# A change to a kernel

A Trainium2 kernel in raw Bass. Each change is traced through the code before it is run; then its result is given, and at the end why.

## The inputs

From the reference program:

~~~python
D_MODEL = 1024
BATCH = 1
SEQ = 512
DEPTH = 1
A_GROUPS = 4
A_GROUP_DIM = 128
A_WIDTH = A_GROUPS * A_GROUP_DIM
CHUNK = 128
N_HEADS = 4
HEAD_DIM = 128
B_WIDTH = N_HEADS * HEAD_DIM
KV_LATENT = 256
ROT_DIM = HEAD_DIM // 4
IDX_HEADS = 4
IDX_DIM = 64
IDX_ROT = IDX_DIM // 4
TOPK_MAX = 256
Q_BLOCK = 128
ROPE_THETA = 500000.0
N_BRANCHES = 2
PEER_HEADS = 8
PEER_KEY_DIM = 256
PEER_HALF = PEER_KEY_DIM // 2
N_KEYS = 128
N_EXPERTS = N_KEYS * N_KEYS
PEER_TOPK = 16
PEER_BLOCK = 128
EPS = 1e-6
SPLITS = (A_WIDTH, A_WIDTH, B_WIDTH, KV_LATENT, IDX_HEADS * IDX_DIM, IDX_DIM, IDX_HEADS, N_BRANCHES * D_MODEL)
IN_WIDTH = sum(SPLITS)
SPLIT_OFFSETS = tuple(int(o) for o in np.cumsum(SPLITS)[:-1])
D_MIX = D_MODEL
NEG = -1e30
FORCE = 1e6
F_FLOOR = 1e-30
NSA_HEADS = 8
NSA_KV_GROUPS = 2
NSA_HD = 64
CMP_LEN = 32
CMP_STRIDE = 16
CMP_HID = 256
SEL_BLOCK = 64
SEL_TOPK = 16
SEL_QBLOCK = 32
WINDOW = 512
WIN_QBLOCK = 128
HG_HEADS = 4
HG_DK = 128
HG_DV = 128
HG_CHUNK = 64
def setup_inputs(seed=0):
    out = dict(first_inputs(seed))
    for name, value in second_inputs(seed + 1).items():
        if name != "x":
            out[name + "_2"] = value
    return out
def setup_inputs(seed=0):
    import zlib
    import numpy as np
    out = dict(_drawn_inputs(seed))
    spreads = {}
    factors = {'norm1_g': 2.828,
     'v_norm_g': 7.087,
     'v_norm_b': 7.105,
     'kv_norm_g': 8.0,
     'q_norm_g': 8.0,
     'k_norm_g': 8.0,
     'norm2_g': 15.238,
     'ffn1_norm_2': 6.747,
     'mix_norm_2': 4.979,
     'cmp_pos_k_2': 200.0,
     'cmp_pos_v_2': 200.0,
     'hgrn_out_norm_2': 25.679,
     'ffn2_norm_2': 25.129,
     'final_norm_2': 21.615}
    for name, (base, spread) in spreads.items():
        noise = np.random.default_rng([zlib.crc32(name.encode()), seed]).standard_normal(out[name].shape)
        drawn = base * np.exp(spread * noise) if base else spread * noise
        out[name] = __import__('jax').numpy.asarray(drawn.astype(out[name].dtype))
    for name, factor in factors.items():
        out[name] = (out[name] * factor).astype(out[name].dtype)
    return out
~~~

## The kernel

This version passes the check below. Parts that the changes do not touch are left out, as marked.

~~~python
from contextlib import ExitStack
import concourse.bass as bass
from concourse import mybir
from concourse.alu_op_type import AluOpType as ALU
ACT = mybir.ActivationFunctionType
AX = mybir.AxisListType
F32 = mybir.dt.float32
F32R = mybir.dt.float32r
I32 = mybir.dt.int32
U32 = mybir.dt.uint32
P = 128
SEQ = 512
D = 1024
KC = D // P
EPS = 1e-6
D_FF = 2752
PANEL = KC * P
RING = 4
SPARSE = 128
# ... lines 20 to 32 left out
class Semaphores:
    def __init__(self):
        self.managers, self.ended, self.zeroed = {}, [], []
    def take(self, nc, name):
        manager = nc.semaphore(name)
        taken = manager.__enter__()
# ... lines 39 to 80 left out
class Gains:
# ... lines 82 to 88 left out
    def of(self, name):
        n = self.names.index(name)
        return self.tile[:, n, :], self.landed[min(n, 1)], 16 * (max(1, len(self.names) - 1) if n else 1)
class Plain:
    def __init__(self, c, name, hT, gain, hi, lo, ahead):
        self.hT, self.hi, self.lo, self.ahead = hT, hi, lo, ahead
        self.gain, self.gain_landed, self.gain_count = gain
        self.high, self.split = self.sems = [c.sem(f"{name}_plain_high"), c.sem(f"{name}_plain_split")]
    def wait_gain(self, eng):
        eng.wait_ge(self.gain_landed, self.gain_count)
    def high_part(self, act, kc):
        act.activation(self.hi[:, kc, :], self.hT[:, kc, :], ACT.Copy, scale=self.gain[:, kc:kc + 1]
                       ).then_inc(self.high, 1)
    def scaled_part(self, act, kc, scaled):
        act.activation(scaled, self.hT[:, kc, :], ACT.Copy, scale=self.gain[:, kc:kc + 1])
    def low_of_scaled(self, pool, kc, scaled):
        pool.wait_ge(self.high, kc + 1)
        pool.tensor_tensor(self.lo[:, kc, :], scaled, self.hi[:, kc, :].bitcast(F32), ALU.subtract
                           ).then_inc(self.split, 1)
    def low_part(self, eng, kc):
        eng.wait_ge(self.high, kc + 1)
        eng.scalar_tensor_tensor(self.lo[:, kc, :], self.hT[:, kc, :], self.gain[:, kc:kc + 1],
                                 self.hi[:, kc, :].bitcast(F32), ALU.mult, ALU.subtract).then_inc(self.split, 1)
# ... lines 112 to 149 left out
    def __init__(self, c, name, hT, gain, sum_ps, sq, xn, stat, rstd=None):
        self.hT, self.sum_ps, self.sq, self.xn = hT, sum_ps, sq, xn
# ... lines 152 to 195 left out
def ffn_stage(nc, first, name, hT, plain, up_w, down_w, norm_g, then_load=None, final=None, spare=None, then_plain=None):
    R = 3
    x_hi, x_lo = plain.hi, plain.lo
    n_up, n_hid = up_w.shape[0] - 1, up_w.shape[0] // 2
# ... lines 200 to 202 left out
    with ExitStack() as ctx:
# ... lines 204 to 216 left out
        HALF = SEQ // 2
# ... lines 218 to 226 left out
        if final is not None:
# ... lines 228 to 238 left out
            (squared, pool_added, vector_added, summed, mean, root, inverse, spread_done, spread_copied, times_gain,
             normed, pool_normed, stored, const) = final_sems = [
# ... lines 241 to 264 left out
        with nc.Block(no_gpsimd_drain=then_plain is not None) as block:
            @block.sync
            def _(sp):
# ... lines 268 to 287 left out
                if final is not None:
                    for half in range(2):
                        tokens = slice(half * HALF, (half + 1) * HALF)
                        for f in (0, 2, 4, 6):
# ... lines 292 to 295 left out
                            sp.dma_start(final[1][:, f:f + 2, tokens], hT[:, f:f + 2, tokens]).then_inc(stored, 16)
                    sp.wait_ge(stored, 16 * KC)
            @block.gpsimd
            def _(pool):
                norm.gpsimd(pool)
                if final is not None:
                    pool.memset(ident[:], 0.0).then_inc(const, 1)
                    pool.wait_ge(const, 1)
                    pool.affine_select(out=ident[:], in_=ident[:], compare_op=ALU.not_equal, fill=1.0, base=0,
                                       pattern=[[-1, P]], channel_multiplier=1).then_inc(const, 1)
                    for half in range(2):
                        tokens = slice(half * HALF, (half + 1) * HALF)
                        for f in range(1, 4):
# ... lines 309 to 311 left out
                            pool.tensor_tensor(squares[0][:, tokens], squares[0][:, tokens], squares[f][:, tokens],
                                               ALU.add).then_inc(pool_added, 1)
                    for half in range(2):
                        tokens = slice(half * HALF, (half + 1) * HALF)
                        pool.wait_ge(spread_copied, half + 1)
                        for i, f in enumerate(POOL_NORMED):
                            pool.wait_ge(times_gain, 2 * half + i + 1)
                            pool.tensor_tensor(hT[:, f, tokens], hT[:, f, tokens], squares[1][:, tokens], ALU.mult
                                               ).then_inc(pool_normed, 1)
                if then_plain is not None:
# ... lines 322 to 324 left out
            @block.scalar
            def _(act):
                panel0.high_part(act)
# ... lines 328 to 334 stand in the diff
                norm.scalar_root(act)
                high_part(act, 3)
                for j in range(n_hid):
# ... lines 338 to 349 left out
                if then_plain is not None:
# ... lines 351 to 356 left out
                if final is not None:
                    def square(half, f):
                        tokens = slice(half * HALF, (half + 1) * HALF)
# ... lines 360 to 362 left out
                        act.activation(squares[f][:, tokens], hT[:, f, tokens], ACT.Square).then_inc(squared, 1)
                    def scale(half):
                        tokens = slice(half * HALF, (half + 1) * HALF)
                        act.wait_ge(squared, KC * half + KC)
                        for f in POOL_NORMED:
                            act.mul(hT[:, f, tokens], hT[:, f, tokens], last_gain[:, f:f + 1]).then_inc(times_gain, 1)
# ... lines 369 to 372 left out
                    def copy_spread(half):
                        tokens = slice(half * HALF, (half + 1) * HALF)
                        act.wait_ge(spread_done, 2 * half + 2)
                        act.copy(squares[1][:, tokens], pool_spreads[half][:, tokens]).then_inc(spread_copied, 1)
# ... lines 377 to 391 left out
            def _(dve):
                norm.wait_gain(dve)
# ... lines 394 to 400 stand in the diff
                norm.vector_inverse(dve)
                low_part(dve, 3)
                for j in range(n_hid):
# ... lines 404 to 413 left out
                    dve.wait_ge(used, min(2 * j + 2, n_up))
# ... lines 415 to 435 left out
                else:
                    def evict(half, f):
                        tokens = slice(half * HALF, (half + 1) * HALF)
# ... lines 439 to 441 left out
                    def add_squares(half, f):
                        tokens = slice(half * HALF, (half + 1) * HALF)
# ... lines 444 to 454 left out
                    def normalize(half, part):
                        tokens = slice(half * HALF, (half + 1) * HALF)
                        dve.wait_ge(spread_done, 2 * half + 1)
                        for f in part:
                            dve.scalar_tensor_tensor(hT[:, f, tokens], hT[:, f, tokens], last_gain[:, f:f + 1],
                                                     spreads[half][:, tokens], ALU.mult, ALU.mult).then_inc(normed, 1)
# ... lines 461 to 481 left out
            def _(pe):
                def up(k):
                    j = k // 2
                    if j >= 2:
                        pe.wait_ge(gate_scaled if k % 2 == 0 else up_scaled, j - 1)
                    if k:
                        pe.wait_ge(split, k + 1)
                    for kc in range(KC):
                        if k == 0:
                            panel0.wait_low(pe, kc)
                            if kc >= plain.ahead:
                                pe.wait_ge(plain.split, kc + 1)
                        cols = slice(kc * P, (kc + 1) * P)
                        w_hi, w_lo = panel0.parts(kc) if k == 0 else (hi[:, k % R, cols], lo[:, k % R, cols])
                        last = three_products(pe, u_ps[j % 2][k % 2][:], w_hi, w_lo,
                                              x_hi[:, kc, :], x_lo[:, kc, :], kc == 0, kc == KC - 1)
                    last.then_inc(used, 1)
# ... lines 499 to 508 left out
                def spread_roots(half):
                    pe.wait_ge(inverse, half + 1)
                    pe.wait_ge(const, 2)
# ... lines 512 to 517 left out
                def last_panels(half):
                    tokens = slice(0, SEQ) if half is None else slice(half * HALF, (half + 1) * HALF)
                    for f in range(KC):
# ... lines 521 to 524 left out
                        three_products(pe, banks[f][:, tokens], hi[:, k % R, cols], lo[:, k % R, cols],
                                       g_hi[:, j, tokens], g_lo[:, j, tokens], False, False, skip=True)
                        k, j = n_all - 1, LAST
                        pe.matmul(banks[f][:, tokens], hi[:, k % R, cols], g_hi[:, j, tokens], start=False, stop=False,
                                  skip_group_check=True)
                        pe.matmul(banks[f][:, tokens], hi[:, k % R, cols], g_lo[:, j, tokens], start=False, stop=True,
                                  skip_group_check=True).then_inc(y_done, 1)
                        if half and f == SUMS_AFTER:
                            pe.wait_ge(evicted, KC + 1)
# ... lines 534 to 541 stand in the diff
                    pe.wait_ge(split, k + 1)
                    pe.wait_ge(hid_split, j + 1)
                    if j >= LAST - 1:
# ... lines 545 to 552 left out
                if final is None:
# ... lines 554 to 564 left out
class PanelStream:
    def __init__(self, c, name, w, x_hi, x_lo, result, function, ring=None):
        self.w, self.x_hi, self.x_lo, self.result, self.n = w, x_hi, x_lo, result, w.shape[0]
# ... lines 568 to 601 left out
    def wait_stored(self, eng, n):
        for s in range(2):
            eng.wait_ge(self.stored[s], 16 + 16 * ((n + 1 - s) // 2))
# ... lines 605 to 617 left out
    def start_low(self, eng):
        eng.sem_inc(self.split, RING)
# ... lines 620 to 633 left out
    def low(self, eng, g, k):
        s = k % RING
        eng.wait_ge(self.high, g * RING + (k + 1))
        eng.tensor_tensor(self.lo[:, s, :], self.raw[s], self.hi[:, s, :].bitcast(F32), ALU.subtract
                          ).then_inc(self.split, 1)
    def tensor(self, pe, g, k, part=slice(0, KC)):
# ... lines 640 to 643 left out
        for kc in range(part.start, part.stop):
# ... lines 645 to 649 left out
class Attention:
    TURNED, WEIGHED, STORED = 2, 3, 4
    def __init__(self, c, name, units, ident, banks=2, pairs=False):
        self.pairs = pairs
# ... lines 654 to 704 left out
    def scalar(self, act, beside=None):
        n = len(self.units)
        for i in range(n + self.TURNED):
            if i >= self.TURNED:
# ... lines 709 to 713 left out
                act.copy(self.probsT[:, j % 2, :w], self.t_ps[j % self.banks][:, :w]).then_inc(self.copied, 1)
            if i < n:
                w = self.units[i]["width"]
                act.wait_ge(self.shifted, i + 1)
                if i >= 2:
                    act.wait_ge(self.turned, i - 1)
# ... lines 720 to 724 left out
    def tensor(self, pe, beside=None, between=None):
        n = len(self.units)
        for i in range(n + self.WEIGHED):
# ... lines 728 to 740 left out
            if self.TURNED <= i < n + self.TURNED:
                j = i - self.TURNED
                pe.wait_ge(self.exped, j + 1)
                if j >= self.banks:
                    pe.wait_ge(self.copied, j - self.banks + 1)
# ... lines 746 to 748 left out
                last.then_inc(self.turned, 1)
            if beside is not None:
                beside(i)
            if i >= self.WEIGHED:
                j = i - self.WEIGHED
                u = self.units[j]
                pe.wait_ge(self.copied, j + 1)
                if j >= 2:
                    pe.wait_ge(self.stored, j - 1)
                blocks = u["width"] // P
# ... lines 759 to 762 left out
def norm_and_project(nc, first, name, hT, x_hi, x_lo, gain, w, dst, plain, then_load=None, x_landed=None, ring=None,
                     lent=None, halves=False):
    n = w.shape[0] - (1 if halves else 0)
    R, BANKS = RING, 6
    with ExitStack() as ctx:
# ... lines 768 to 780 left out
        high, split, product, taken = named = [c.sem(f"{name}_{x}") for x in ("high", "split", "product", "taken")]
# ... lines 782 to 796 left out
        with nc.Block() as block:
            @block.sync
            def _(sp):
# ... lines 800 to 812 left out
                if then_load is not None:
# ... lines 814 to 816 left out
            def _(pool):
                norm.gpsimd(pool)
                if lent is not None:
# ... lines 820 to 822 left out
            def _(act):
                norm.wait_gain(act)
                panel0.high_part(act)
                for kc in range(plain.ahead, KC):
# ... lines 827 to 833 stand in the diff
                high_part(act, 3)
                high_part(act, 4)
                norm.scalar_root(act)
                for k in range(n):
                    if k + 5 < n:
                        high_part(act, k + 5)
                    if k < KC:
                        act.wait_ge(norm.xn_ready, k + 1)
                        act.copy(x_hi[:, k, :], norm.xn[:, k % 2, :]).then_inc(norm.x_high, 1)
                if lent is not None:
# ... lines 844 to 846 left out
            @block.vector
            def _(dve):
                norm.wait_gain(dve)
# ... lines 850 to 856 stand in the diff
                low_part(dve, 3)
                low_part(dve, 4)
                norm.vector_inverse(dve)
                def x_low(kc):
                    dve.wait_ge(norm.x_high, kc + 1)
                    dve.tensor_tensor(x_lo[:, kc, :], norm.xn[:, kc % 2, :], x_hi[:, kc, :].bitcast(F32),
                                      ALU.subtract).then_inc(norm.x_split, 1)
                for k in range(n):
                    dve.wait_ge(product, k + 1)
                    dve.tensor_tensor(dst[:, k, :], ps[k % BANKS][:], norm.rstd, ALU.mult
                                      ).then_inc(taken, 1)
# ... lines 868 to 878 left out
            def _(pe):
                for k in range(n):
                    if k:
                        pe.wait_ge(split, k + 1)
                    if k >= BANKS:
                        pe.wait_ge(taken, k - BANKS + 1)
                    for kc in range(KC):
# ... lines 886 to 889 left out
                        cols = slice(kc * P, (kc + 1) * P)
                        w_hi, w_lo = panel0.parts(kc) if k == 0 else (hi[k % R][:, cols], lo[k % R][:, cols])
# ... lines 892 to 898 stand in the diff
    n, R, BANKS = w.shape[0], RING, 4
    with ExitStack() as ctx:
# ... lines 901 to 906 left out
        high, split, product, taken = named = [c.sem(f"{name}_{x}") for x in ("high", "split", "product", "taken")]
# ... lines 908 to 910 left out
        with nc.Block() as block:
# ... lines 912 to 920 left out
            def _(act):
                def plain_high(k):
                    act.wait_ge(taken, k + 1)
# ... lines 924 to 937 left out
            def _(dve):
# ... lines 939 to 945 left out
                for k in range(n):
# ... lines 947 to 953 left out
                    dve.tensor_tensor(hT[:, k, :], hT[:, k, :], ps[k % BANKS][:], ALU.add).then_inc(taken, 1)
            @block.tensor
            def _(pe):
                for k in range(n):
                    if k:
                        pe.wait_ge(split, k + 1)
                    if k >= BANKS:
                        pe.wait_ge(taken, k - BANKS + 1)
# ... lines 962 to 982 left out
class Smalls:
# ... lines 984 to 988 left out
        self.gains = c.sb("m1_gains", [P, 4])
# ... lines 990 to 996 left out
    def load(self, sp, d):
# ... lines 998 to 1001 left out
        sp.dma_start(self.gains[:], d["gains"]).then_inc(self.landed, 16)
# ... lines 1003 to 1008 left out
class Gates:
    def __init__(self, c, first, w, x_hi, x_lo, out, result):
        self.first, self.turn = first, first.loads + 1
        self.w, self.x_hi, self.x_lo, self.out, self.result, self.n = w, x_hi, x_lo, out, result, w.shape[0]
# ... lines 1013 to 1040 left out
    def part(self, pe, ps, k, kc):
# ... lines 1042 to 1058 left out
def prepare_and_select(nc, smalls, gs, gs_stored, proj, kT, vv, wi, ident, select, ya_hi, ya_lo):
    with ExitStack() as ctx:
        c = Chip(nc, ctx)
        ones = c.sb("m1_ones", [P, P])
        wsT, bs, vg, vb, gains = smalls.wsT, smalls.bs, smalls.vg, smalls.vb, smalls.gains
        wuk, wuv, rot, inv, posi = smalls.wuk, smalls.wuv, smalls.rot, smalls.inv, smalls.posi
        pos = c.sb("m1_pos", [P, SEQ])
# ... lines 1066 to 1080 left out
        turned = c.sb("m1_turned", [P, SEQ])
# ... lines 1082 to 1085 left out
        S = {x: c.sem(f"m1_{x}") for x in (
            "const", "twice", "masked", "gelu", "vt", "ln_var", "ln_sd", "vnorm", "seq", "sq", "job", "took", "ms", "root", "rstd",
            "half", "angle", "sines", "normed", "off", "centred", "gated", "low", "z", "relu", "added", "causal", "scored", "copied")}
# ... lines 1089 to 1102 left out
        with nc.Block() as block:
# ... lines 1104 to 1226 left out
            def _(dve):
# ... lines 1228 to 1293 left out
                def gated(g):
# ... lines 1295 to 1537 left out
def attend_selected(nc, first, proj, kT, vv, select, ident, yb_hi, yb_lo, then_load):
    with ExitStack() as ctx:
# ... lines 1540 to 1549 left out
        turned, high, low = named = [c.sem(f"yb_{x}") for x in ("turned", "high", "low")]
        TURN_AT = {N_HEADS * t + 8: t for t in range(TILES - 1)}
        LAST = TILES - 1
        def place(x, t):
# ... lines 1554 to 1603 left out
def merge_and_project(nc, first, w_merge, gates, w_o, hT, then_load, ya_hi, ya_lo, yb_hi, yb_lo, m_hi, m_lo, plain):
    n_all, R, G, BANKS = 2 * KC, RING, 3, 4
    POOL_LOWS = KC + 2
    with ExitStack() as ctx:
# ... lines 1608 to 1617 left out
        S = {x: c.sem(f"mg_{x}") for x in ("high", "split0", "early_split", "pool_split", "late_split", "product", "gated", "a", "b",
                                           "merged", "m_high", "m_split", "taken")}
# ... lines 1620 to 1632 left out
        with nc.Block() as block:
# ... lines 1634 to 1649 left out
            def _(act):
# ... lines 1651 to 1655 left out
                def gated(n):
# ... lines 1657 to 1708 left out
                    dve.tensor_tensor(hT[:, f, :], hT[:, f, :], ps[f % BANKS][:], ALU.add).then_inc(S["taken"], 1)
# ... lines 1710 to 1773 left out
PEER_HEADS = 8
N_KEYS = 128
PEER_TOPK = 16
HALVES = 2 * PEER_HEADS
SLOTS = PEER_HEADS * PEER_TOPK
EARLY_CHUNKS = (56, 72)
def route_tokens(nc, stream, units, qT, keys, keys_landed, iota, packed, chosen, parted):
    with ExitStack() as ctx:
# ... lines 1782 to 1791 left out
        place = c.sb("rt_place", [P, PEER_HEADS, PEER_TOPK], U32)
# ... lines 1793 to 1805 left out
        S = {x: c.sem(f"rt_{x}") for x in ("const", "scored", "copied", "searched", "seq", "shifted",
                                           "exped", "resulted", "turned", "stored", "listed")}
        with nc.Block() as block:
# ... lines 1809 to 1888 left out
            def _(dve):
# ... lines 1890 to 1912 left out
                def list_chosen(t, count, to):
# ... lines 1914 to 1920 left out
                    gates = dve.tensor_copy(to[:, 2, :].bitcast(F32), gate)
# ... lines 1922 to 1965 left out
def build_routing(nc, stream, done, iota, packed, routing, load_ahead, ahead):
# ... lines 1967 to 1976 left out
    with ExitStack() as ctx:
# ... lines 1978 to 1986 left out
        S = {x: c.sem(f"br_{x}") for x in ("parts", "distance", "rows", "equal", "cols", "product", "taken",
                                           "stored0", "stored1")}
        stored = [S["stored0"], S["stored1"]]
        hot_shape, both_shape = [P, B, N_KEYS], [P, B, 2, N_KEYS]
        with nc.Block() as block:
            @block.vector
            def _(dve):
                gates = packed[:, 2, SPARSE:]
# ... lines 1995 to 2121 left out
def combine_experts(nc, first, stream, ahead, hT, hidden, routing, chosen, parted, table, gathered, down_w, then_load, then_plain):
# ... lines 2123 to 2125 left out
    with ExitStack() as ctx:
# ... lines 2127 to 2144 left out
        AHEAD, BATCH = 6, 8
        with nc.Block(no_gpsimd_drain=True) as block:
# ... lines 2147 to 2191 left out
            def _(dve):
# ... lines 2193 to 2221 left out
                def weigh(b):
                    part = slice(b * BATCH, (b + 1) * BATCH)
# ... lines 2224 to 2313 left out
def experts(nc, first, gains, hT, x_hi, x_lo, s_hi, s_lo, d, routing, hidden, gathered, plain, then_plain):
    searching = EARLY_CHUNKS[0]
    with ExitStack() as ctx:
# ... lines 2317 to 2323 left out
        ring = Ring(raws, *(x[:].rearrange("p (k a) s -> p k (a s)", a=PANEL // SEQ) for x in (s_hi, s_lo)))
        stream = PanelStream(c, "up", d["peer_u"], x_hi, x_lo, hidden, ACT.Gelu_apprx_tanh, ring)
        with ExitStack() as inner:
# ... lines 2327 to 2332 left out
            with ExitStack() as projecting:
                own_ring = Ring(raws, *(Chip(nc, projecting).sb(x, [P, RING, PANEL], F32R) for x in ("pq_hi", "pq_lo")))
                norm_and_project(nc, first, "pq", hT, x_hi, x_lo, gains.of("norm2_g"), d["peer_wq"], qT, plain,
                                 load_keys_and_units, ring=own_ring)
            route_tokens(nc, stream, searching, qT, keys, keys_landed, iota, packed, chosen, parted)
        ahead = Ahead(c)
# ... lines 2339 to 2341 left out
        def load_ahead(sp):
            for k in range(RING):
                sp.wait_ge(stream.split, stream.n + k + 1)
                sp.dma_start(ring.raw[k], down(k)).then_inc(ahead.b_landed[k], 16)
            sp.dma_start(ahead.route[:, 0], routing_of(routing, 0, RING)).then_inc(ahead.r_landed[0], 16)
            stream.wait_stored(sp, RING)
            for k in range(RING):
                sp.dma_start(ahead.unit[:, k, :], hidden[k, :, SPARSE:]).then_inc(ahead.h_landed[k], 16)
# ... lines 2350 to 2352 left out
NSA_HEADS = 8
NSA_GROUPS = 2
NSA_HD = 64
CMP_LEN = 32
CMP_STRIDE = 16
CMP_HID = 256
CMP_BLOCKS = (SEQ - CMP_LEN) // CMP_STRIDE + 1
HG_HEADS = 4
F_FLOOR = 1e-30
NQ0, KCMP, VCMP, KSEL, VSEL, KWIN, VWIN, GL = 0, 4, 5, 6, 7, 8, 9, 10
# ... lines 2363 to 2371 left out
def project_and_compress(nc, first, gain, hT, plain, d, proj, hg, f, qp, rstd, vsel, vwin, gates, o_tok, ident, far):
    scale = float(NSA_HD) ** -0.5
    NB = CMP_BLOCKS
    BOTH = NSA_GROUPS * NB
    SLOT, HALF = P // 4, P // 2
    R = 3
    n_nsa, n = len(NSA_ORDER), len(NSA_ORDER) + len(HG_FIRST)
    EARLY = 6
    PART = 8
    PAIRS = CMP_LEN // 2
    N_PARTS = 2 * PAIRS // PART
    PAIR = [slice(0, 2), slice(2, 4)]
    x_hi, x_lo = plain.hi, plain.lo
# ... lines 2385 to 2388 left out
    with ExitStack() as ctx:
# ... lines 2390 to 2395 left out
        pos = c.sb("cp_pos", [P, 2, CMP_LEN])
        blocks = c.sb("cp_blocks", [P, 2, PAIRS, NSA_GROUPS, NB])
        hidden = c.sb("cp_hidden", [P, 2, 2, NSA_GROUPS, NB])
        kcT = c.sb("cp_kcT", [P, 4, NSA_GROUPS, SLOT])
        vc = c.sb("cp_vc", [P, NSA_GROUPS, 4 * NSA_HD])
        cbias = c.sb("cp_cbias", [P, NSA_HEADS, TILES, NB])
        away = c.sb("cp_away", [P, TILES, NB])
# ... lines 2403 to 2405 left out
        pT = c.sb("cp_pT", [P, NSA_GROUPS, P])
# ... lines 2407 to 2410 left out
        turn_ps = [c.ps(f"cp_turn{i}", [P, SEQ]) for i in range(2)]
        pT_ps = [c.ps(f"cp_pTps{i}", [P, SEQ]) for i in range(2)]
        o_ps = c.ps("cp_ops", [P, SEQ])
# ... lines 2414 to 2420 stand in the diff
        panel0 = FirstPanel(c, "p2", first, hi[:, 0, :], lo[:, 0, :], S["high"], S["split"])
        parts_landed = [c.sem(f"cp_part_landed{i}") for i in range(N_PARTS)]
        z, q, gate = (hg[:, x:x + 4, :] for x in (HF, HQ, HG))
# ... lines 2424 to 2431 left out
            return (*panel_ps, *turn_ps, pT_ps[0])[k] if k < EARLY else panel_ps[k % 3]
        def flat(x):
# ... lines 2434 to 2439 stand in the diff
                SEMAPHORES.zero(sp)
                def load(k):
# ... lines 2442 to 2444 left out
                def load_part(i):
                    kv, at = i % 2, i // 2 * 2 * PART
                    for odd in range(2):
                        part = slice(odd * NSA_HD, (odd + 1) * NSA_HD)
                        sp.dma_start(w1_part(i)[part], d["cmp_w1"][kv][part, at + odd:at + 2 * PART:2, :]
# ... lines 2450 to 2452 left out
                sp.dma_start(pos[:], d["cmp_pos"]).then_inc(S["w"], 16)
                sp.dma_start(w2k[:, :, NSA_HD:2 * NSA_HD], d["cmp_w2"][:, 0]).then_inc(S["w"], 16)
# ... lines 2455 to 2462 left out
            def _(pool):
                norm.gpsimd(pool)
                pool.memset(ident[:], 0.0).then_inc(S["const"], 1)
                pool.memset(w2k[:, :, 0:NSA_HD], 0.0).then_inc(S["const"], 1)
                pool.memset(w2k[:, :, 2 * NSA_HD:], 0.0).then_inc(S["const"], 1)
                pool.wait_ge(S["const"], 3)
                pool.affine_select(out=ident[:], in_=ident[:], compare_op=ALU.not_equal, fill=1.0, base=0,
                                   pattern=[[-1, P]], channel_multiplier=1).then_inc(S["const"], 1)
                pool.iota(away[:], pattern=[[-P, TILES], [CMP_STRIDE, NB]], base=CMP_LEN - 1,
                          channel_multiplier=-1, allow_small_or_imprecise_dtypes=True).then_inc(S["const"], 1)
                pool.iota(far[:], pattern=[[1, 7 * P]], base=-3 * P, channel_multiplier=-1,
                          allow_small_or_imprecise_dtypes=True).then_inc(S["const"], 1)
                pool.wait_ge(S["const"], 6)
                pool.affine_select(out=far[:], in_=far[:], compare_op=ALU.is_ge, fill=MASKED, base=3 * P,
                                   pattern=[[-1, 7 * P]], channel_multiplier=1).then_inc(S["const"], 1)
                for h in range(NSA_HEADS):
                    pool.tensor_scalar(cbias[:, h], away[:], slope_of(h), None, ALU.mult).then_inc(S["const"], 1)
                pool.wait_ge(S["const"], 7 + NSA_HEADS)
# ... lines 2481 to 2486 stand in the diff
                pool.memset(hidden_rows, 0.0).then_inc(S["zeros"], 1)
                pool.wait_ge(S["gates"], TILES)
                first = gates[:, 0, 0:3 * NSA_HEADS:3]
                pool.affine_select(out=first, in_=first, compare_op=ALU.is_ge, fill=0.0, base=1 - CMP_LEN,
                                   pattern=[[0, NSA_HEADS]], channel_multiplier=1).then_inc(S["gated"], 1)
            @block.tensor
            def _(pe):
                def panel(k):
                    if k:
                        pe.wait_ge(S["split"], k + 1)
                    if k >= EARLY:
                        pe.wait_ge(S["taken"], (k - 3 if k >= EARLY + 3 else k - EARLY) + 1)
                    for kc in range(KC):
# ... lines 2500 to 2505 left out
                        last = three_products(pe, bank(k)[:], w_hi, w_lo,
                                              x_hi[:, kc, :], x_lo[:, kc, :], kc == 0, kc == KC - 1)
                    last.then_inc(S["product"], 1)
                def turn(t):
                    if t == 0:
                        pe.wait_ge(S["const"], 4)
                        pe.wait_ge(S["taken"], 5)
                    if t >= 2:
                        pe.wait_ge(S["copied"], t - 1)
# ... lines 2515 to 2517 left out
                    last.then_inc(S["turned"], 1)
                def hidden_part(i):
                    pe.wait_ge(parts_landed[2 * i], 2 * 16)
# ... lines 2521 to 2527 stand in the diff
                            last = pe.matmul(pT_ps[0][kv * HALF:kv * HALF + BOTH, :CMP_HID],
                                             blocks[:, kv, pair].rearrange("p g n -> p (g n)"), w1_part(2 * i + kv)[:, j, :],
                                             start=pair == 0, stop=pair == PAIRS - 1)
                    last.then_inc(S["part_used"], 1)
                def turn_hidden():
# ... lines 2533 to 2535 left out
                    last.then_inc(S["hturned"], 1)
                def keys_and_values():
                    pe.wait_ge(S["w"], 16 * 3)
                    pe.wait_ge(S["hidden"], 1)
                    for g in range(NSA_GROUPS):
                        for i in range(2):
                            at = NSA_HD * (1 - g)
# ... lines 2543 to 2549 left out
                def score(t):
                    if t == 0:
                        pe.wait_ge(S["kcopied"], 1)
                        pe.wait_ge(S["copied"], TILES)
                        pe.wait_ge(S["taken"], 9)
# ... lines 2555 to 2561 left out
                def turn_weights(t):
# ... lines 2563 to 2565 left out
                    for g in range(NSA_GROUPS):
# ... lines 2567 to 2569 left out
                def result(t):
# ... lines 2571 to 2573 left out
                    for g in range(NSA_GROUPS):
                        last = pe.matmul(o_ps[:, g * 4 * NSA_HD:(g + 1) * 4 * NSA_HD], pT[:, g, :], vc[:, g, :],
                                         start=True, stop=True)
# ... lines 2577 to 2583 stand in the diff
                    if k in (PART_AT + 1, PART_AT + 3):
                        hidden_part((k - PART_AT) // 2)
                    if k == HTURN_AT:
# ... lines 2587 to 2597 left out
            def _(act):
# ... lines 2599 to 2612 left out
                def behind(k):
                    for t in TURN_AT.get(k, ()):
                        act.wait_ge(S["turned"], t + 1)
                        act.activation(gates[:, t, :], turn_ps[t % 2][:, 2 * P:2 * P + 3 * NSA_HEADS], ACT.Sigmoid
                                       ).then_inc(S["gates"], 1)
                    if k in (13, 15):
                        e = PAIR[(k - 13) // 2]
                        act.wait_ge(S["taken"], n_nsa + e.stop)
                        act.activation(flat(f[:, e]), flat(z[:, e]), ACT.Sigmoid).then_inc(S["sig"], 1)
                        act.activation(flat(z[:, e]), flat(z[:, e]), ACT.Sigmoid, scale=-1.0).then_inc(S["nsig"], 1)
                    if k == GELU_AT:
                        act.wait_ge(S["part_used"], 2)
                        act.wait_ge(S["zeros"], 4)
                        for kv in range(2):
                            rows = slice(kv * HALF, kv * HALF + BOTH)
# ... lines 2628 to 2634 left out
                    if k in (17, n - 1):
                        e = PAIR[k - 17]
                        act.wait_ge(S["taken"], n_nsa + 4 + e.stop)
                        act.activation(flat(q[:, e]), flat(q[:, e]), ACT.Silu).then_inc(S["silu"], 1)
                norm.wait_gain(act)
# ... lines 2640 to 2646 stand in the diff
                high_part(3)
                norm.scalar_root(act)
                act.wait_ge(S["lb_shift"], 1)
# ... lines 2650 to 2657 left out
            def _(dve):
# ... lines 2659 to 2667 left out
                def take(k):
                    dve.wait_ge(S["product"], k + 1)
                    if NQ0 <= (NSA_ORDER[k] if k < n_nsa else -1) < NQ0 + 4:
                        r = NSA_ORDER[k] - NQ0
                        dve.scalar_tensor_tensor(place_of(k), bank(k)[:], qscale[:, r:r + 1], rstd[:], ALU.mult, ALU.mult
# ... lines 2673 to 2692 stand in the diff
                    dve.wait_ge(S["scored"], t + 1)
                    if t >= 2:
                        dve.wait_ge(S["pturned"], t - 1)
                    scores = turn_ps[t % 2][:, :NSA_HEADS * SLOT].rearrange("p (r g n) -> p g r n", g=NSA_GROUPS, n=SLOT)
                    for g in range(NSA_GROUPS):
                        heads = slice(4 * g, 4 * g + 4)
                        then(dve.tensor_tensor(now[:, heads], scores[:, g, :, :NB], cbias[:, heads, t, :], ALU.add))
                    then(dve.tensor_reduce(top[:], now, AX.X, ALU.max))
                    dve.tensor_tensor(now, now, top[:].unsqueeze(2).broadcast_to(wide), ALU.subtract
                                      ).then_inc(S["shifted"], 1)
                def weigh(t):
                    now = s[:, t % 2, :, :NB]
# ... lines 2705 to 2724 left out
                def behind(k):
                    for t in TURN_AT.get(k, ()):
                        dve.wait_ge(S["gates"], t + 1)
                        then(dve.tensor_copy(vsel[:, t, :], turn_ps[t % 2][:, 0:P]))
                        dve.tensor_copy(vwin[:, t, :], turn_ps[t % 2][:, P:2 * P]).then_inc(S["copied"], 1)
                    if k == HTURN_AT:
                        dve.wait_ge(S["hturned"], 1)
                        turned = pT_ps[1][:, :2 * P].rearrange("p (i kv c) -> p kv i c", i=2, kv=2)
                        dve.tensor_copy(hidden[:].rearrange("p a b g n -> p a b (g n)"), turned[:, :, :, :BOTH]
                                        ).then_inc(S["hidden"], 1)
                    if k == KC_AT:
# ... lines 2736 to 2740 left out
                        for h in range(NSA_HEADS):
                            part = slice(h // 4 * NSA_HD, (h // 4 + 1) * NSA_HD)
# ... lines 2743 to 2745 left out
                        dve.wait_ge(S["biases"], 1)
                        dve.wait_ge(S["gated"], 1)
# ... lines 2748 to 2759 left out
                        forget((k - 14) // 2)
                norm.wait_gain(dve)
# ... lines 2762 to 2768 stand in the diff
                    dve.memset(qscale[part, h % 4:h % 4 + 1], 1.0 / slope_of(h)).then_inc(S["scaling"], 1)
                low_part(2)
# ... lines 2771 to 2777 left out
                low_part(5)
                take(1)
# ... lines 2780 to 2790 stand in the diff
                dve.wait_ge(S["lb_exp"], 1)
                then(dve.reciprocal(lb[:], lb_e[:]))
# ... lines 2793 to 2802 left out
def attend_and_recur(nc, first, att, c, w_hg, then_load, proj, hg, f, qp, rstd, ident, out_norm, o_tok, x_hi, x_lo):
    HT = HG_HEADS * TILES // 2
    n_units = len(att.units)
    R, N_LAST = 2, len(HG_LAST)
# ... lines 2807 to 2816 left out
    pairs = c.sb("hg_pairs", [P, HG_HEADS * TILES, P])
# ... lines 2818 to 2824 left out
    S = {x: c.sem(f"hg_{x}") for x in (
        "high", "split0", "split", "product", "taken", "gate", "gain", "zeros", "masks", "v_turned", "v_copied", "paired", "same", "scored", "doubled", "keys_doubled", "masked",
        "k_turned", "k_copied", "added", "state", "whole", "squared", "mean", "root", "inverse", "normed",
        "y_turned", "y", "y_high", "y_low", "o_turned", "o_high", "o_low")}
# ... lines 2829 to 2856 left out
    with nc.Block() as block:
# ... lines 2858 to 2868 left out
        def _(pool):
            pool.memset(flat(pairs[:]), 0.0).then_inc(S["zeros"], 1)
            pool.memset(flat(masks[:]), 1.0).then_inc(S["masks"], 1)
            def mask(m):
                size, blocks = 1 << m, P // 2 >> m
# ... lines 2874 to 3080 left out
        def _(dve):
            def take(k):
                dve.wait_ge(S["product"], k + 1)
                dve.tensor_tensor(hg[:, HG_LAST[k], :], panel_ps[:], rstd[:], ALU.mult).then_inc(S["taken"], 1)
# ... lines 3085 to 3100 left out
            def place(m, e):
# ... lines 3102 to 3131 left out
            def gated(t):
# ... lines 3133 to 3182 left out
def second_mixer(nc, first, gains, hT, plain, d):
    x_hi, x_lo = plain.hi, plain.lo
    with ExitStack() as ctx:
# ... lines 3186 to 3188 left out
        proj = c.sb("n_proj", [P, N_PROJ2, SEQ])
# ... lines 3190 to 3192 left out
        gates = c.sb("n_gates", [P, TILES, 3 * NSA_HEADS])
# ... lines 3194 to 3196 left out
        def unit(t, h, branch):
            part = slice(h // 4 * NSA_HD, (h // 4 + 1) * NSA_HD)
# ... lines 3199 to 3209 left out
def build_program(nc, a, out):
    with ExitStack() as ctx:
        ctx.callback(SEMAPHORES.release_all)
        c = Chip(nc, ctx)
        hT = c.sb("hT", [P, KC, SEQ])
        x_hi, x_lo = (c.sb(x, [P, KC, SEQ], F32R) for x in ("x_hi", "x_lo"))
        routing = nc.dram_tensor("routing", [DENSE // TOKENS, N_KEYS, N_KEYS, TOKENS], F32).ap()
        hidden = nc.dram_tensor("hidden", [sum(EARLY_CHUNKS), P, SEQ], F32).ap()
        a["gates"] = nc.dram_tensor("gates", [2 * KC, P, SEQ], F32).ap()
        first = First(c)
        gains = Gains(c, ("norm1_g", "norm2_g", "ffn1_norm", "mix_norm", "ffn2_norm", "final_norm"))
# ... lines 3221 to 3223 left out
        with nc.Block() as block:
            @block.sync
            def _(sp):
                SEMAPHORES.zero(sp)
                gains.load(sp, a, gains.names[:1], 0)
# ... lines 3229 to 3235 left out
            def _(act):
                act.wait_ge(prime, 1)
# ... lines 3238 to 3245 stand in the diff
            first_mixer(nc, first, gains, x_landed, hT, x_hi, x_lo, s_hi, s_lo, a, pq_plain)
            experts(nc, first, gains, hT, x_hi, x_lo, s_hi, s_lo, a, routing, hidden, gathered, pq_plain, ffn1_plain)
        ffn_stage(nc, first, "ffn1", hT, ffn1_plain, a["gu1"], down(a["down1"]), gains.of("ffn1_norm"),
                  lambda sp: first.load(sp, a["w_nsa"][NSA_ORDER[0]]), then_plain=mix_plain)
        second_mixer(nc, first, gains, hT, mix_plain, a)
        with ExitStack() as back:
            z_hi, z_lo = (Chip(nc, back).sb(x, [P, KC, SEQ], F32R) for x in ("z_hi", "z_lo"))
            ffn2_plain = Plain(Chip(nc, back), "ffn2", hT, gains.of("ffn2_norm"), z_hi, z_lo, KC - 1)
            project_onto(nc, first, "wo2", x_hi, x_lo, a["w_out"], hT, lambda sp: first.load(sp, a["gu2"][0]), ffn2_plain)
            ffn_stage(nc, first, "ffn2", hT, ffn2_plain, a["gu2"], down(a["down2"]), gains.of("ffn2_norm"),
                      final=(gains.of("final_norm"), out), spare=(x_hi, x_lo))
# ... lines 3257 to 3268 left out
        for at in heads:
# ... lines 3270 to 3274 left out
def laid_out(inputs):
    import numpy as np
    I = {k: np.asarray(v) for k, v in inputs.items()}
    cat, stack, whole = np.concatenate, np.stack, np.ascontiguousarray
    w_in = I["w_in"][0]
    at = [512, 1024, 1536, 1792, 2048, 2112, 2116]
    k_idx = w_in[:, at[4]:at[5]]
    w_in1 = cat([w_in[:, :at[4]], k_idx, k_idx, w_in[:, at[5]:at[5] + P]], 1)
    gates = w_in[:, at[6]:]
# ... lines 3284 to 3298 left out
    return dict(
# ... lines 3300 to 3302 left out
        gains=columns(cat([I["kv_norm_g"][0], I["q_norm_g"][0], I["k_norm_g"][0]])),
# ... lines 3304 to 3311 left out
        ffn1_norm=columns(I["ffn1_norm_2"][0]), gu1=gate_up(I["ffn1_w_gu_2"][0]), down1=down(I["ffn1_w_down_2"][0]),
        mix_norm=columns(I["mix_norm_2"][0]), w_nsa=panels(w_nsa), w_hg=panels(w2[:, gl + 3 * NSA_HEADS:]),
# ... lines 3314 to 3336 left out
~~~

## The check

Each version is built for the chip and then run in the instruction-level simulator with its race detector on. The run must end, and the outputs must be finite and agree with the reference within bounds. A version can fail by a data race, a semaphore race, a deadlock, NaN or inf, wrong values, a read of memory that it has not written, or a refusal by the build. The simulator fills memory that was never written with NaN and refuses most reads of bytes that still belong to an earlier tile.

## Change 1, to the kernel above

~~~diff
--- before.py
+++ after.py
@@ -328,7 +328,7 @@
                 plain.wait_gain(act)
                 for kc in range(plain.ahead, KC):
                     plain.high_part(act, kc)
-                    if kc == max(3, plain.ahead):
+                    if kc == (KC - 1 if plain.ahead else 3):
                         high_part(act, 1)
                 high_part(act, 2)
                 norm.scalar_squares(act)
@@ -394,7 +394,7 @@
                 panel0.low_part(dve)
                 for kc in range(plain.ahead, KC):
                     plain.low_part(dve, kc)
-                    if kc == max(3, plain.ahead):
+                    if kc == (KC - 1 if plain.ahead else 3):
                         low_part(dve, 1)
                 low_part(dve, 2)
                 norm.vector_add(dve)
@@ -534,8 +534,9 @@
                             sum_squares(0)
                 up(0)
                 up(1)
+                up(2)
                 norm.tensor(pe)
-                for k in range(2, n_up):
+                for k in range(3, n_up):
                     up(k)
                 for j in range(n_hid):
                     k = n_up + j
@@ -827,7 +828,7 @@
                     if x_landed is not None and kc % 2 == 0:
                         act.wait_ge(x_landed[kc // 2], 16)
                     plain.high_part(act, kc)
-                    if kc == max(3, plain.ahead):
+                    if kc == (KC - 1 if plain.ahead else 3):
                         high_part(act, 1)
                 high_part(act, 2)
                 norm.scalar_squares(act)
@@ -850,7 +851,7 @@
                 panel0.low_part(dve)
                 for kc in range(plain.ahead, KC):
                     plain.low_part(dve, kc)
-                    if kc == max(3, plain.ahead):
+                    if kc == (KC - 1 if plain.ahead else 3):
                         low_part(dve, 1)
                 low_part(dve, 2)
                 norm.vector_add(dve)
@@ -892,7 +893,7 @@
                         last = three_products(pe, ps[k % BANKS][:], w_hi, w_lo,
                                               plain.hi[:, kc, :], plain.lo[:, kc, :], kc == 0, kc == KC - 1)
                     last.then_inc(product, 1)
-                    if k == 1:
+                    if k == (1 if ring is None else 2):
                         norm.tensor(pe)
     SEMAPHORES.end_stage([*norm.sems, *landed, *named, *panel0.sems, *plain.sems])
 def project_onto(nc, first, name, x_hi, x_lo, w, hT, then_load, plain):
@@ -2414,7 +2415,7 @@
         norm = NormStage(c, "p2", hT, gain, o_ps, o_tok[:, 0:2], None, o_tok[:, 2:4], rstd[:])
         S = {x: c.sem(f"cp_{x}") for x in (
             "high", "split", "product", "taken",
-            "w", "hturned", "hidden", "const", "scaling", "biases", "turned", "copied", "gates", "gated", "blocks",
+            "w", "hturned", "hidden", "const", "scaling", "biases", "turned", "copied", "gates", "gated", "blocks", "pool_blocks",
             "part_used", "hid", "gelu", "kc", "kcopied", "scored", "seq", "shifted", "exped", "weights", "pturned", "pcopied",
             "out", "stored", "zeros", "lb", "lb_shift", "lb_exp", "sig", "nsig", "silu", "f", "key", "query")}
         landed = [c.sem(f"p_landed{i}") for i in range(R)]
@@ -2434,6 +2435,20 @@
             return x.rearrange("p h s -> p (h s)")
         def raw_of(k):
             return raw[:, k % R, :] if k else first.raw[:]
+        def fill_blocks(eng, kv, filled):
+            eng.wait_ge(S["taken"], kv + 1)
+            tile = (KCMP, VCMP)[kv]
+            for a in range(2):
+                tokens = proj[:, tile, CMP_STRIDE * a:CMP_STRIDE * (a + NB)]
+                place = pos[:, kv, CMP_STRIDE * a:CMP_STRIDE * (a + 1)]
+                pairs = slice(CMP_STRIDE // 2 * a, CMP_STRIDE // 2 * (a + 1))
+                for odd in range(2):
+                    for g in range(NSA_GROUPS):
+                        part = slice(g * NSA_HD, (g + 1) * NSA_HD)
+                        eng.tensor_tensor(blocks[odd * NSA_HD:(odd + 1) * NSA_HD, kv, pairs, g, :],
+                                          tokens[part].rearrange("p (c r) -> p r c", r=CMP_STRIDE)[:, odd::2, :],
+                                          place[part][:, odd::2].unsqueeze(2).broadcast_to(
+                                              [NSA_HD, CMP_STRIDE // 2, NB]), ALU.add).then_inc(filled, 1)
         with nc.Block() as block:
             @block.sync
             def _(sp):
@@ -2481,6 +2496,8 @@
                 pool.affine_select(out=cbias[:], in_=cbias[:], compare_op=ALU.is_ge, fill=MASKED,
                                    base=1 - CMP_LEN, pattern=[[0, NSA_HEADS], [P, TILES], [-CMP_STRIDE, NB]],
                                    channel_multiplier=1).then_inc(S["biases"], 1)
+                pool.wait_ge(S["w"], 16 * 3)
+                fill_blocks(pool, 0, S["pool_blocks"])
                 pool.memset(kcT[:], 0.0).then_inc(S["zeros"], 1)
                 pool.memset(vc[:], 0.0).then_inc(S["zeros"], 1)
                 pool.memset(s[:], 0.0).then_inc(S["zeros"], 1)
@@ -2521,7 +2538,8 @@
                     pe.wait_ge(parts_landed[2 * i + 1], 2 * 16)
                     if i == 0:
                         pe.wait_ge(S["taken"], EARLY)
-                        pe.wait_ge(S["blocks"], 16)
+                        pe.wait_ge(S["pool_blocks"], 8)
+                        pe.wait_ge(S["blocks"], 8)
                     for j in range(PART):
                         pair = i * PART + j
                         for kv in range(2):
@@ -2577,7 +2595,7 @@
                     last.then_inc(S["out"], 1)
                 for k in range(n):
                     panel(k)
-                    if k == 1:
+                    if k == 2:
                         norm.tensor(pe)
                     for t in TURN_AT.get(k, ()):
                         turn(t)
@@ -2640,7 +2658,7 @@
                 panel0.high_part(act)
                 for kc in range(plain.ahead, KC):
                     plain.high_part(act, kc)
-                    if kc == max(3, plain.ahead):
+                    if kc == (KC - 1 if plain.ahead else 3):
                         high_part(1)
                 high_part(2)
                 norm.scalar_squares(act)
@@ -2673,20 +2691,6 @@
                                                  ).then_inc(S["taken"], 1)
                     else:
                         dve.tensor_tensor(place_of(k), bank(k)[:], rstd[:], ALU.mult).then_inc(S["taken"], 1)
-                def fill_blocks(kv):
-                    dve.wait_ge(S["taken"], kv + 1)
-                    tile = (KCMP, VCMP)[kv]
-                    for a in range(2):
-                        tokens = proj[:, tile, CMP_STRIDE * a:CMP_STRIDE * (a + NB)]
-                        place = pos[:, kv, CMP_STRIDE * a:CMP_STRIDE * (a + 1)]
-                        pairs = slice(CMP_STRIDE // 2 * a, CMP_STRIDE // 2 * (a + 1))
-                        for odd in range(2):
-                            for g in range(NSA_GROUPS):
-                                part = slice(g * NSA_HD, (g + 1) * NSA_HD)
-                                dve.tensor_tensor(blocks[odd * NSA_HD:(odd + 1) * NSA_HD, kv, pairs, g, :],
-                                                  tokens[part].rearrange("p (c r) -> p r c", r=CMP_STRIDE)[:, odd::2, :],
-                                                  place[part][:, odd::2].unsqueeze(2).broadcast_to(
-                                                      [NSA_HD, CMP_STRIDE // 2, NB]), ALU.add).then_inc(S["blocks"], 1)
                 wide = [P, NSA_HEADS, NB]
                 def shift(t):
                     now = s[:, t % 2, :, :NB]
@@ -2762,7 +2766,7 @@
                 panel0.low_part(dve)
                 for kc in range(plain.ahead, KC):
                     plain.low_part(dve, kc)
-                    if kc == max(3, plain.ahead):
+                    if kc == (KC - 1 if plain.ahead else 3):
                         low_part(1)
                 for h in range(NSA_HEADS):
                     part = slice(h // 4 * NSA_HD, (h // 4 + 1) * NSA_HD)
@@ -2780,11 +2784,10 @@
                 low_part(6)
                 take(2)
                 dve.wait_ge(S["w"], 16 * 3)
-                fill_blocks(0)
                 take(3)
                 low_part(7)
                 take(4)
-                fill_blocks(1)
+                fill_blocks(dve, 1, S["blocks"])
                 dve.wait_ge(S["scaling"], NSA_HEADS)
                 take(5)
                 low_part(8)
@@ -3238,8 +3241,8 @@
                 act.copy(primed[:], primed[:])
         def down(w):
             return lambda n: w[bass.ds(n, 1)].rearrange("o p f -> p (o f)")
-        ffn1_plain = Plain(c, "ffn1", hT, gains.of("ffn1_norm"), x_hi, x_lo, 2)
-        mix_plain = Plain(c, "mix", hT, gains.of("mix_norm"), x_hi, x_lo, 2)
+        ffn1_plain = Plain(c, "ffn1", hT, gains.of("ffn1_norm"), x_hi, x_lo, 4)
+        mix_plain = Plain(c, "mix", hT, gains.of("mix_norm"), x_hi, x_lo, 4)
         with ExitStack() as front:
             s_hi, s_lo = (Chip(nc, front).sb(x, [P, KC, SEQ], F32R) for x in ("s_hi", "s_lo"))
             pq_plain = Plain(Chip(nc, front), "pq", hT, gains.of("norm2_g"), s_hi, s_lo, KC - 1)
~~~

### Trace

1. The hunks, in order.
- `ffn_stage` ACT and DVE: `high_part(…,1)` and `low_part(…,1)` move from `kc == max(3, plain.ahead)` to `KC-1` when `ahead` is nonzero.
- `ffn_stage` PE: `up(2)` now precedes `norm.tensor(pe)`. It touches `split`, `gate_scaled`, `u_ps`, `used`.
- `norm_and_project` ACT and DVE: the same move of panel 1's parts.
- `norm_and_project` PE: `norm.tensor` comes after k = 2 when `ring` is given (the "pq" call).
- `project_and_compress`: new semaphore `pool_blocks`.
- `fill_blocks` takes an engine and a semaphore. It touches `proj`, `pos`, `blocks`, `S["taken"]`.
- GpSimd waits `S["w"]` ≥ 48 and runs `fill_blocks(pool, 0, …)` ahead of the memsets counted on `S["zeros"]`.
- `hidden_part` waits `pool_blocks` ≥ 8 and `blocks` ≥ 8 instead of `blocks` ≥ 16.
- PE `norm.tensor` comes after `panel(2)`.
- ACT and DVE panel 1 parts move as above.
- The DVE-only `fill_blocks` is removed, and DVE keeps kv = 1.
- `ffn1_plain` and `mix_plain` get `ahead` 4 instead of 2.

2. The moved panel 1 condition. With `ahead` 0 both forms give 3. With `ahead` 7 ("pq", "ffn2") both give 7. With `ahead` 4 the loop runs kc = 4, 5, 6, 7 and the part fires once at 7. Each panel is still split once, in the order 1, 2, 3, so `high` and `split` keep their counts. `low_part(dve, kc)` waits `plain.high` ≥ kc+1, which is 5 to 8, and ACT issues those parts before panel 1. No cycle appears here.

3. `up(2)` before the norm sums in `ffn_stage`. For k = 2, j = 1, so `if j >= 2` is false and no `gate_scaled` wait is made. The only wait is `split` ≥ 3.
- DVE order: `low_part(dve, 2)`, `norm.vector_add`, `norm.vector_inverse`, `low_part(dve, 3)`.
- ACT order: `high_part(act, 2)`, `norm.scalar_squares`, `norm.scalar_root`, `high_part(act, 3)`.
- Can `split` reach 3 without PE's norm sums? Both panel 2 parts come before every norm step on their engines, so it can.
- With R = 3, panel 2 uses slot 2 and needs no earlier slot freed.
- The bank is `u_ps[1][0]`, distinct from `u_ps[0][0]` and `u_ps[0][1]`.
- `up(3)` needs `split` ≥ 4, which lies behind `vector_inverse`, and `norm.tensor` is issued before it.
- The `sum_ps` given to this `NormStage` is left out. Whether it aliases `u_ps[1][0]` cannot be settled from the printed lines.

4. "pq" with `norm.tensor` after k = 2. `BANKS` = 6, so k = 2 writes `ps[2]` with no `taken` wait. It needs `split` ≥ 3 from `low_part(dve, 2)`, which precedes `vector_add`. RING = 4 gives panel 2 a fresh slot. Panels 3 and 4 are split before `scalar_root` and `vector_inverse`; slot 0 for panel 4 depends at most on product 0, already issued. `taken` first moves after the inverse, and PE first waits on it at k = 6, after the sums. The order resolves.

5. `project_and_compress` with `norm.tensor` after `panel(2)`. `panel(2)` waits `S["split"]` ≥ 3 and writes `bank(2)` = `panel_ps[2]`. The norm sums go to `o_ps`, a different tensor. DVE runs `low_part(2)` right after the `qscale` memsets. Lines 2771 to 2777 are left out, but the next printed calls are `low_part(5)` and `take(1)`, so `low_part(2)` precedes them all. ACT runs `high_part(2)` before `scalar_squares`. `turn(t)` waits `taken` ≥ 5, which needs `rstd`. A turn at k ≤ 1 would now precede the sums; at k = 0 that would already have hung, and `turn` reads `taken` 5, the product of panel 4, so PE cannot place it before k = 4.

6. Counts of `fill_blocks`. Two `a` × two `odd` × two `g` give 8 increments per call. `pool_blocks` ends at 8 and `blocks` ends at 8, matching the two waits. Each semaphore now has a single incrementing engine, so neither wait can be met by a mixture. `hidden_part(1)` follows on PE after both waits have been passed in part 0.

7. Ordering of GpSimd's reads. `pos` lands through `S["w"]`; `pool.wait_ge(S["w"], 16 * 3)` is the full count also used by PE and DVE. `proj[:, KCMP]` is written by `take(0)`, and `eng.wait_ge(S["taken"], 1)` covers it, as `taken` is raised by DVE only, on the writing instruction. Columns read are 0 to 496 and 16 to 512 with NB = 31, inside SEQ. `blocks[…, kv = 0]` and `blocks[…, kv = 1]` are disjoint in the free dimension, and the eight GpSimd writes are disjoint by `odd`, `pairs` and `g`. The Trainium skill's page "GPSIMD Engine Reference" warns that consecutive Pool instructions are no barrier between cores; none of these eight reads what another writes.

8. Legality on GpSimd. `proj`, `pos` and `blocks` are all `c.sb`, so no PSUM operand is involved. Both inputs start at partition g·64. The output starts at odd·64, so for odd ≠ g the data moves 64 partitions. The same page says each core works on its own 16 partitions for `tensor_tensor`, which raises the question of whether such a shift is accepted. The inputs agree with each other, and the Trainium skill does not say that the build refuses an output at another quadrant start. This stays an open risk of refusal, not a shown fault.

9. Delayed memsets. `kcT`, `vc`, `s` and `hidden_rows` are now zeroed after `taken` ≥ 1. Does `take(0)` depend on `zeros`? It waits only `S["product"]` ≥ 1 after the norm, and `norm.gpsimd(pool)` ran first on GpSimd. ACT waits `S["zeros"]` ≥ 4 at `GELU_AT`, the full count, before touching the hidden rows. Later users follow `gelu`, `hturned`, `kc` in the chain. `pool.wait_ge(S["gates"], TILES)` comes afterwards, and the turns wait for `const` ≥ 4 and `taken` ≥ 5 and, from t = 2, for `copied` ≥ t - 1.

10. Waits lost with DVE's `fill_blocks(0)`. It held `dve.wait_ge(S["taken"], 1)`. `fill_blocks(dve, 1, …)` waits `taken` ≥ 2, which covers it from there on. Between the two lie `take(3)`, `low_part(7)` and `take(4)`, which write other tiles and do not read `proj[:, KCMP]`. A later overwrite of that tile is not printed.

11. `ahead` = 4. The earlier stage must now write `x_hi` and `x_lo` chunks 0 to 3 and raise `high` and `split` to 4. Those loops, in `combine_experts` and lines 322 to 324 and 351 to 356, are left out. The consumers read `plain.ahead` throughout, and `pe.wait_ge(plain.split, kc + 1)` starts at kc = 4 with value 5, consistent with four parts made earlier. Nothing printed contradicts that.

12. Weighing. The printed waits resolve without a cycle, and the split counts 8 + 8 match. The riskiest new access is GpSimd's read of `proj` and write of `blocks`, closed by `eng.wait_ge(S["taken"], kv + 1)` and `pe.wait_ge(S["pool_blocks"], 8)`. The residual risks are the partition shift on GpSimd, the unseen `sum_ps` bank and the unseen producers for `ahead` = 4. The version is expected to pass.

Verdict before the run: it passes the check (chance of passing: 66 in 100).

### Result

The version failed with a data race.

~~~text
RaceCondition: Serialization hazard (Pool instruction with Q7 core 4 reading SBUF partitions 64-79 then Pool instruction with Q7 core 0 reading SBUF partitions 64-79): the earlier instruction is Pool instruction #506 and engine Pool is only synchronized with Pool instructions through #505 when the current instruction issues; two Q7 cores both reading, or both writing, the same 16 SBUF partitions at the same time can corrupt data and hang the Pool engine (seen on trn2 hardware). Make the Pool engine wait for the earlier instruction's completion before it issues the current one.
Earlier instruction:
I-17499 :  PL TensorScalarAffineSelect out=[dt.float32@cp_cbias_set:[[992, 128], [1, 992]]] in=[R[Pool_val_-246811958_17500], dt.float32@cp_cbias_set:[[992, 128], [1, 992]]] base=-31 pattern=[[0, 8], [128, 4], [-16, 31]] channel_multiplier=1 compare_op=AluOpType.is_ge fill_value=nan  update:S[cp_biases]++1
Current instruction:
I-17505 :  PL TensorTensor out=[dt.float32@cp_blocks_set+31:[[1984, 64], [62, 8], [1, 31]]] in=[dt.float32@n_proj_set+362496:[[5632, 64], [2, 8], [16, 31]], dt.float32@cp_pos_set+4096:[[64, 64], [2, 8], [0, 31]]] op=AluOpType.add  update:S[cp_pool_blocks]++1
~~~

## Trying a fix

The earlier instruction, #506, is the `affine_select` on `cbias`: all 128 partitions, so Q7 core 4 reads 64-79. The current one, I-17505, is the second of `fill_blocks(pool, 0, …)`: 362496 = 64·5632 + 4·512 and 4096 = 64·64, hence g = 1. Cores count from the operand's start, so core 0 reads 64-79. The last `const` wait synchronizes Pool only through #505; the waits on `w` and `taken` do not cover #506. The added `fill_blocks(pool, …)` call set it off. Pool must wait `biases` ≥ 1 before it. The same slip stands behind it: odd = 1 writes 64-79 with core 0, then the `kcT` memset, likely spanning all partitions, with core 4. Waiting `pool_blocks` ≥ 8 mends that; the eight adds keep one core mapping.

~~~diff
--- before.py
+++ after.py
@@ -2498,5 +2498,7 @@
                                    channel_multiplier=1).then_inc(S["biases"], 1)
                 pool.wait_ge(S["w"], 16 * 3)
+                pool.wait_ge(S["biases"], 1)
                 fill_blocks(pool, 0, S["pool_blocks"])
+                pool.wait_ge(S["pool_blocks"], 8)
                 pool.memset(kcT[:], 0.0).then_inc(S["zeros"], 1)
                 pool.memset(vc[:], 0.0).then_inc(S["zeros"], 1)
~~~

Both changes of core mapping, into the eight adds and out of them, now have a completion wait. `biases` reaches 1 from the select and `pool_blocks` reaches 8 from the adds, both issued before their waits on Pool, so neither wait adds a cycle. No space is taken. What remains is the left-out code: the producers for `ahead` = 4, and users of the later-zeroed tiles, which likely wait for `zeros`. A pass is likelier than not. Chance of passing: 80 in 100.

The patched version passed the check.

The pass confirms that the two waits suffice in the simulator, with none among the eight adds; the patched version was not run on a chip. The patch cures the fault. No run had the `biases` wait without the `pool_blocks` wait, so the need for the second rests on the printed code. The `kcT` memset does span all partitions, since its printed first dimension is `P`. That the users of the zeroed tiles wait for `zeros` is partly a guess at left-out lines.

## Why change 1 failed

The deciding rule comes from the message: two Q7 cores must not both read, or both write, the same 16 partitions at once, here in different tensors. Before the change the shifted adds ran on DVE, and the `affine_select` on `cbias` was followed on GpSimd by memsets and, after the wait on `S["gates"]`, an in-place `affine_select` on `gates`.

The message says that this can corrupt data and hang the Pool engine, as seen on trn2 hardware.

The trace in hindsight. Steps 7 and 8 each held half of the fault. Step 7 cited the missing barrier between cores and closed with "none of these eight reads what another writes". That is true, but it assumed read-after-write is the only cross-core hazard, and it skipped the neighbouring `affine_select` on `cbias`.

Step 8 found that "Both inputs start at partition g·64", but weighed only the move of 64 partitions, as "an open risk of refusal". A start at 64 is enough for the fault, with or without the move. The patched version keeps the shift on GpSimd and builds, so that risk was empty. Step 8 also repeated that each core works on its own 16 partitions and did not ask which ones: the cores are counted from the operand's start partition, so core 0 reads 64-79 here.

The printed code showed the rest: input `part` follows `g`, the output follows `odd`, and GpSimd waits for neither `biases` before the fills nor `pool_blocks` after them. Step 12 named the riskiest access but closed it with waits that do not order the fills against the Pool instructions beside them.

To carry over. When an instruction moves to GpSimd, work out from the start partition of each operand which core touches which 16 partitions, in it and in the Pool instructions before and after. Where different cores touch the same 16 partitions, check for a completion wait between the instructions, for two reads or two writes as well as read-after-write.
